# A change to a kernel

A Trainium2 kernel in Tile. Each change is traced through the code before it is run; then its result is given, and at the end why.

## The inputs

From the reference program:

~~~python
D_MODEL = 1024
BATCH = 1
SEQ = 128
DEPTH = 4
DEC_BATCH = 1
DEC_SEQ = 512
PAST_LEN = 128
GRID_W = 64
N_MIXERS = 4
N_FNET = (DEPTH + 3) // 4
N_ATTN = (DEPTH + 2) // 4
N_POOL = (DEPTH + 1) // 4
N_GMLP = DEPTH // 4
N_GROUPS = 4
GROUP_W = D_MODEL // N_GROUPS
HEAD_DIM = 128
N_Q_HEADS = D_MODEL // HEAD_DIM
N_KV_HEADS = 2
Q_PER_KV = N_Q_HEADS // N_KV_HEADS
Q_W = N_Q_HEADS * HEAD_DIM
KV_W = N_KV_HEADS * HEAD_DIM
QKV_W = Q_W + 2 * KV_W
Q_BLOCK = 128
ROPE_THETA = 10000.0
POOL_HALF = (1, 2, 4, 8)
CHUNK = 128
GMLP_W = 2 * D_MODEL
GMLP_GROUPS = 4
GMLP_GW = GMLP_W // GMLP_GROUPS
D_FF = ((8 * D_MODEL // 3 + 127) // 128) * 128
ALPHA = (2 * DEPTH) ** 0.25
BETA = (8 * DEPTH) ** -0.25
LN_EPS = 1e-6
kernel_name = "hybrid_diffusion_prefix_trunk_step"
F32 = jnp.float32
~~~

The reference program's inputs, by name, type and shape:

~~~text
x_prompt: float32 [1, 128, 1024]
x_sample: float32 [1, 512, 1024]
cache_k: float32 [1, 1, 128, 2, 128]
cache_v: float32 [1, 1, 128, 2, 128]
c: float32 [1, 1024]
c_ctx: float32 [1024]
w_mod: float32 [4, 1024, 6144]
b_mod: float32 [4, 6144]
ln_g: float32 [4, 2, 1024]
ln_b: float32 [4, 2, 1024]
ffn_w_up: float32 [4, 1024, 5632]
ffn_conv_w: float32 [4, 3, 2816]
ffn_conv_b: float32 [4, 2816]
ffn_w_down: float32 [4, 2816, 1024]
fnet_w_o: float32 [1, 1024, 1024]
attn_w_qkv: float32 [1, 1024, 1536]
attn_q_norm: float32 [1, 128]
attn_k_norm: float32 [1, 128]
attn_w_o: float32 [1, 1024, 1024]
pool_w: float32 [1, 4, 256, 256]
pool_scale: float32 [1, 1024]
gmlp_w_in: float32 [1, 1024, 4096]
gmlp_b_in: float32 [1, 4096]
gmlp_ln_g: float32 [1, 2048]
gmlp_ln_b: float32 [1, 2048]
gmlp_w_s: float32 [1, 4, 128, 128]
gmlp_b_s: float32 [1, 4, 128]
gmlp_w_o: float32 [1, 2048, 1024]
~~~

## The kernel

This version passes the check below.

~~~python
import math
from contextlib import ExitStack
import numpy as np
import concourse.bass as bass
import concourse.tile as tile
from concourse import mybir
F32 = mybir.dt.float32
F32R = mybir.dt.float32r
AF = mybir.ActivationFunctionType
ALU = mybir.AluOpType
AX = mybir.AxisListType
D = 1024
NK = 8
TS = 512
TP = 128
T = TS + TP
DEPTH = 4
DFF = 2816
NJ = DFF // 128
ALPHA = (2 * DEPTH) ** 0.25
EPS = 1e-6
EPS_POST = EPS / (ALPHA * ALPHA)
NQ = 8
NKV = 2
POOL_HALF = (1, 2, 4, 8)
NGRP = 4
GMW = 2 * D
HALVES = ((0, 256), (256, 640))
HW = 384
SEGS = (((0, 256, 0),), ((256, 512, 0), (512, 640, 1)))
FFN_CHUNKS = ((0, 7), (7, 14), (14, 22))
SKEW = 5
KEEP = 5
HSKEW = 8
VSKEW = 2
BAND_RANGE = ((0, 136), (120, 264), (248, 392), (376, 512), (512, 640))
BAND_KIND = (0, 1, 1, 2, 3)
LNT = 5
BG = 1.0
V_LNG = 0
V_LNB = V_LNG + DEPTH * 2 * NK
V_BMOD = V_LNB + DEPTH * 2 * NK
V_CW = V_BMOD + DEPTH * 48
V_CB = V_CW + DEPTH * 3 * NJ
V_PS = V_CB + DEPTH * NJ
V_BU = V_PS + NK
V_QG = V_BU + 16
V_KG = V_QG + 1
V_C = V_KG + 1
V_CC = V_C + NK
V_N = V_CC + NK
class Kern:
    def __init__(self, ctx, tc, a, upto=None, dbg=None):
        self.tc, self.nc, self.a = tc, tc.nc, a
        self.upto, self.dbg = upto, dbg
        self.n = 0
        P = lambda name, bufs, **kw: ctx.enter_context(tc.tile_pool(name=name, bufs=bufs, **kw))
        self.cp = P("cp", 1)
        self.actp = P("actp", 16)
        self.hlp = P("hlp", 6)
        self.rawp = P("rawp", 4)
        self.tmpp = P("tmpp", 7)
        self.smp = P("smp", 2)
        PS = bass.MemoryType.PSUM
        self.mmp = P("mmp", 4, space=PS)
        self.bcp = P("bcp", 3, space=PS)
        self.stp = P("stp", 1, space=PS)
    def nm(self, s):
        self.n += 1
        return f"{s}{self.n}"
    def act(self, shape=(128, 2, T), dt=F32R):
        return self.actp.tile(list(shape), dt, tag="act", name=self.nm("act"))
    def tmp(self, shape, dt=F32):
        return self.tmpp.tile(list(shape), dt, tag="tmp", name=self.nm("tmp"))
    def raw(self, shape):
        return self.rawp.tile(list(shape), F32, tag="raw", name=self.nm("raw"))
    def small(self, tag, shape, bufs=2):
        return self.smp.tile(list(shape), F32, tag=tag, name=self.nm(tag), bufs=bufs)
    def mm(self, shape=(128, 512)):
        return self.mmp.tile(list(shape), F32, tag="mm", name=self.nm("mm"))
    def bc(self, shape=(128, 512)):
        return self.bcp.tile(list(shape), F32, tag="bc", name=self.nm("bc"))
    def st(self, shape):
        return self.stp.tile(list(shape), F32, tag="st", name=self.nm("st"))
    def load(self, dst, src):
        self.nc.sync.dma_start(dst, src)
    def unit(self, src, shape, e=None):
        nc = self.nc
        r = self.raw(shape)
        self.load(r, src)
        hl = self.hlp.tile([128, 2] + list(shape[1:]), F32R, tag="hl", name=self.nm("hl"))
        nc.scalar.copy(hl[:, 0], r)
        (e or nc.vector).tensor_sub(hl[:, 1], r, hl[:, 0])
        return hl
    def split(self, dst, src):
        self.nc.scalar.copy(dst[:, 0], src)
        self.nc.vector.tensor_sub(dst[:, 1], src, dst[:, 0])
    def mm3(self, out, lhs, rhs, start, stop):
        t = self.nc.tensor
        t.matmul(out, lhs[0], rhs[0], start=start, stop=False)
        t.matmul(out, lhs[0], rhs[1], start=False, stop=False)
        t.matmul(out, lhs[1], rhs[0], start=False, stop=stop)
    def vec(self, col, n=1):
        return self.vecs[:, col:col + n]
    def consts(self):
        nc, a = self.nc, self.a
        cp = self.cp
        self.vecs = cp.tile([128, V_N], F32, name="vecs")
        self.load(self.vecs, a["vecs"])
        idt = self.raw([128, 128])
        self.load(idt, a["ident"])
        self.identr = cp.tile([128, 128], F32R, name="identr")
        nc.scalar.copy(self.identr, idt)
        self.ident = self.identr[:, :].bitcast(F32)
        self.onesD = cp.tile([128, 1], F32, name="onesD")
        nc.vector.memset(self.onesD, 1.0 / D)
        self.ones1 = cp.tile([128, 1], F32, name="ones1")
        nc.vector.memset(self.ones1, 1.0)
        self.onesH = cp.tile([128, 1], F32, name="onesH")
        nc.vector.memset(self.onesH, 1.0 / 128)
        self.mhalf = cp.tile([128, 8], F32, name="mhalf")
        nc.vector.memset(self.mhalf, -0.5)
        self.x = cp.tile([128, NK, T], F32, name="x")
        self.cond = cp.tile([128, NK, 2], F32, name="cond")
        nc.scalar.activation(self.cond[:, :, 0], self.vec(V_C, NK), AF.Silu)
        nc.scalar.activation(self.cond[:, :, 1], self.vec(V_CC, NK), AF.Silu)
        self.condr = cp.tile([128, NK, 4], F32R, name="condr")
        nc.scalar.copy(self.condr[:, :, 0:2], self.cond)
        nc.vector.tensor_sub(self.condr[:, :, 2:4], self.cond, self.condr[:, :, 0:2])
        self.sel = cp.tile([4, 2], F32, name="sel")
        nc.vector.tensor_add(self.sel, self.ident[0:4, 0:2], self.ident[0:4, 2:4])
        self.cbc = cp.tile([128, 2, D], F32, name="cbc")
        for g in range(2):
            for i in range(2):
                ps = self.mm()
                for k in range(4):
                    nc.tensor.matmul(ps[:, 128 * k:128 * k + 128], self.cond[:, 4 * i + k, g:g + 1].to_broadcast([128, 128]),
                                     self.ident, start=True, stop=True)
                nc.scalar.copy(self.cbc[:, g, 512 * i:512 * i + 512], ps)
        self.bgq, self.bgf = [], 0.0
        self.mod = [cp.tile([128, 6, NK, 2], F32, name=f"mod{i}") for i in range(DEPTH)]
    def mod_post(self, L, ft, n, ps):
        nc = self.nc
        ch, kt = divmod(ft, NK)
        dst = self.mod[L][:, ch, kt:kt + n, :]
        nc.vector.tensor_tensor(out=dst, in0=ps, in1=self.vec(V_BMOD + 48 * L + ft, n).unsqueeze(2)
                                .to_broadcast([128, n, 2]), op=ALU.add)
        if ch in (1, 4):
            nc.vector.tensor_scalar(out=dst, in0=dst, scalar1=1.0, scalar2=None, op0=ALU.add)
        elif ch in (2, 5):
            nc.vector.tensor_scalar(out=dst, in0=dst, scalar1=1.0 / ALPHA, scalar2=None, op0=ALU.mult)
    def mod_mv(self, fb):
        nc = self.nc
        us = [self.unit(self.a["wmod0"][fb, i], [128, 2, 512]) for i in range(4)]
        ps = self.mm([4, 512])
        for k in range(NK):
            for p in range(2):
                nc.tensor.matmul(ps, self.condr[:, k, :], us[k // 2][:, p, k % 2], start=(k == 0 and p == 0),
                                 stop=(k == NK - 1 and p == 1))
        sb = self.tmp([4, 512])
        nc.scalar.copy(sb, ps)
        pt = self.st([128, 4, 2])
        for i in range(4):
            nc.tensor.matmul(pt[:, i, :], sb[:, 128 * i:128 * i + 128], self.sel, start=True, stop=True)
        self.mod_post(0, 4 * fb, 4, pt)
    def mod_dve(self, L, f0, f1):
        nc = self.nc
        acc = self.small("macc", [128, f1 - f0, 2, 2], bufs=1)
        for f in range(f0, f1):
            r = self.raw([128, D])
            self.load(r, self.a["wmod"][L - 1, f])
            for i in range(2):
                sl = slice(512 * i, 512 * i + 512)
                for g in range(2):
                    nc.vector.scalar_tensor_tensor(out=self.bc(), in0=r[:, sl], scalar=1.0, in1=self.cbc[:, g, sl],
                                                   op0=ALU.mult, op1=ALU.mult, accum_out=acc[:, f - f0, g, i:i + 1])
                yield
        nc.vector.tensor_add(acc[:, :, :, 0], acc[:, :, :, 0], acc[:, :, :, 1])
        for f in range(f0, f1, NK):
            self.mod_post(L, f, NK, acc[:, f - f0:f - f0 + NK, :, 0])
    def bg(self, n):
        self.bgf += n
        n = int(self.bgf)
        self.bgf -= n
        while n > 0 and self.bgq:
            try:
                next(self.bgq[0])
                n -= 1
            except StopIteration:
                self.bgq.pop(0)
    def bg_all(self):
        while self.bgq:
            self.bg(100)
    def m(self, L, ch, kt, g):
        return self.mod[L][:, ch, kt, g:g + 1]
    def sums_new(self, half):
        w = HALVES[half][1] - HALVES[half][0]
        if w <= 256:
            t = self.tmp([128, 2, w])
            return t[:, 0], t[:, 1], []
        return self.tmp([128, w]), self.tmp([128, w]), []
    def sums_add(self, S, z, t=None, scale=None, bias=None, pool=True):
        nc = self.nc
        s1, s2, seen = S
        src, kw = (z, {}) if t is None else (t, dict(scale=scale, bias=bias))
        if not seen:
            nc.scalar.activation(s2, src, AF.Square, **kw)
            seen.extend([z, None, pool])
            return
        sq = self.small("lnt", [128, z.shape[1]], LNT)
        nc.scalar.activation(sq, src, AF.Square, **kw)
        nc.gpsimd.tensor_add(s1, z, seen[0] if seen[0] is not None else s1)
        self.sums_end(S)
        seen[0], seen[1] = None, sq
    def sums_end(self, S):
        if S[2][1] is not None:
            (self.nc.gpsimd if S[2][2] else self.nc.vector).tensor_add(S[1], S[1], S[2][1])
            S[2][1] = None
    def ln_stats(self, S, half, eps):
        nc, v = self.nc, self.nc.vector
        a, b = HALVES[half]
        nt = (b - a) // 128
        S[2][2] = False
        self.sums_end(S)
        st = self.st([128, 2, 3])
        for q in range(2):
            for t in range(nt):
                nc.tensor.matmul(st[:, q, t:t + 1], S[q][:, 128 * t:128 * t + 128], self.onesD, start=True, stop=True)
        cv = self.small("lnv", [128, 2, 3])
        w = self.small("lnw", [128, 3])
        n = slice(0, nt)
        v.tensor_copy(cv[:, 0, n], st[:, 0, n])
        nc.scalar.activation(w[:, n], st[:, 0, n], AF.Square)
        v.tensor_sub(w[:, n], st[:, 1, n], w[:, n])
        v.tensor_scalar(out=w[:, n], in0=w[:, n], scalar1=0.0, scalar2=eps, op0=ALU.max, op1=ALU.add)
        nc.gpsimd.tensor_tensor(out=cv[:, 1, n], in0=w[:, n], in1=self.mhalf[:, n], op=ALU.pow)
        out = []
        for i in range(2):
            ps = self.bc()
            for t in range(nt):
                nc.tensor.matmul(ps[:, 128 * t:128 * t + 128], cv[:, i, t:t + 1].to_broadcast([128, 128]), self.ident,
                                 start=True, stop=True)
            out.append(ps[:, 0:b - a])
        return out
    def ln1(self, MU, R, L, which, half, k, S=None):
        nc = self.nc
        a, b = HALVES[half]
        z = self.x[:, k, a:b]
        scale = self.vec(V_LNG + 16 * L + 8 * which + k)
        bias = self.vec(V_LNB + 16 * L + 8 * which + k)
        t = self.small("lnt", [128, b - a], LNT)
        nc.vector.tensor_sub(t, z, MU)
        nc.vector.tensor_mul(t, t, R)
        nc.scalar.activation(z, t, AF.Identity, scale=scale, bias=bias)
        if S is not None:
            self.sums_add(S, z, t, scale, bias, pool=False)
    def ln2(self, MU, R, L, ch, half, k, box):
        nc = self.nc
        a, b = HALVES[half]
        t = self.small("lnt", [128, b - a], LNT)
        nc.vector.tensor_sub(t, self.x[:, k, a:b], MU)
        nc.vector.tensor_mul(t, t, R)
        hf = box.get("hf")
        if hf is not None:
            dst = hf[k // 2][:, k % 2, a:b]
        elif half == 0:
            dst = box["h32"][:, k, :]
        else:
            dst = t
        for s0, s1, g in SEGS[half]:
            sl = slice(s0 - a, s1 - a)
            nc.scalar.activation(dst[:, sl], t[:, sl], AF.Identity, scale=self.m(L, ch + 1, k, g), bias=self.m(L, ch, k, g))
        if half == 1 and hf is None:
            h = box["h"][k]
            nc.scalar.copy(h[:, 0, a:b], t)
            (nc.gpsimd if k % 2 else nc.vector).tensor_sub(h[:, 1, a:b], t, h[:, 0, a:b])
    def late(self, box):
        a, b = HALVES[0]
        for k in range(NK):
            self.split(box["h"][k][:, :, a:b], box["h32"][:, k, :])
    def evac(self, ps, L, ch, m, half, gate=None):
        nc = self.nc
        a, _ = HALVES[half]
        for s0, s1, g in SEGS[half]:
            sc = self.m(L, ch, m, g) if gate is None else gate[:, m, g:g + 1]
            nc.vector.scalar_tensor_tensor(out=self.x[:, m, s0:s1], in0=ps[:, s0 - a:s1 - a], scalar=sc,
                                           in1=self.x[:, m, s0:s1], op0=ALU.mult, op1=ALU.add)
    def project(self, gs, units, L, ch, after):
        ws = {}
        for half in range(2):
            S = self.sums_new(half)
            a, b = HALVES[half]
            for m in (range(NK) if half == 0 else range(NK - 1, -1, -1)):
                if half == 0 or m < NK - KEEP:
                    ws[m] = units(m)
                ps = self.mm([128, b - a])
                n = len(gs)
                for i in range(n):
                    self.mm3(ps, ws[m](i), (gs[i][:, 0, a:b], gs[i][:, 1, a:b]), i == 0, i == n - 1)
                self.evac(ps, L, ch, m, half)
                self.sums_add(S, self.x[:, m, a:b])
            after(half, S)
    def new_h(self):
        return [self.act() for _ in range(NK)]
    def up_mm(self, hs, w, half):
        a, b = HALVES[half]
        ps = self.mm([128, b - a])
        for k in range(NK):
            self.mm3(ps, (w[:, 0, k], w[:, 1, k]), (hs[k][:, 0, a:b], hs[k][:, 1, a:b]), k == 0, k == NK - 1)
        return ps
    def up_mm32(self, h32, w):
        a, b = HALVES[0]
        ps = self.mm([128, b - a])
        for k in range(NK):
            self.nc.tensor.matmul(ps, w[:, k, :], h32[:, k, :], start=k == 0, stop=k == NK - 1)
        return ps
    def raw_unit(self, src, shape=(128, NK, 128)):
        r = self.raw(shape)
        self.load(r, src)
        return r
    def ffn_a(self, ap, ps, half):
        nc = self.nc
        if half == 0:
            nc.scalar.copy(ap[:, 1:257], ps)
        else:
            nc.scalar.copy(ap[:, 257:513], ps[:, 0:256])
            nc.scalar.copy(ap[:, 514:642], ps[:, 256:384])
    def ffn_g(self, L, j, ap, bA, bB):
        nc = self.nc
        cw = lambda i: self.vec(V_CW + (3 * L + i) * NJ + j)
        c = self.tmp([128, 641])
        nc.scalar.activation(c, ap[:, 0:641], AF.Identity, scale=cw(0), bias=self.vec(V_CB + L * NJ + j))
        for i in (1, 2):
            nc.vector.scalar_tensor_tensor(out=c, in0=ap[:, i:i + 641], scalar=cw(i), in1=c, op0=ALU.mult, op1=ALU.add)
        nc.scalar.activation(c, c, AF.Gelu_apprx_tanh)
        g = self.tmp([128, T])
        nc.vector.tensor_mul(g[:, 0:256], c[:, 0:256], bA)
        nc.vector.tensor_mul(g[:, 256:512], c[:, 256:512], bB[:, 0:256])
        nc.vector.tensor_mul(g[:, 512:640], c[:, 513:641], bB[:, 256:384])
        o = self.act()
        self.split(o, g)
        return o
    def pads(self, ap):
        for c in (0, 513, 642):
            self.nc.gpsimd.memset(ap[:, c:c + 1], 0.0)
    def ffn(self, L, box, side, after):
        nc, a = self.nc, self.a
        hs, h32 = box["h"], box["h32"]
        gs = {}
        def wu(i):
            return self.unit(a["wup"][L, i], [128, NK, 128])
        def skew():
            held = []
            for j in range(SKEW):
                t = self.act([128, T + 3 + 256], F32)
                self.pads(t)
                self.ffn_a(t, self.up_mm32(h32, self.raw_unit(a["wup"][L, 2 * j])), 0)
                nc.scalar.copy(t[:, T + 3:T + 259], self.up_mm32(h32, self.raw_unit(a["wup"][L, 2 * j + 1])))
                held.append(t)
            self.late(box)
            for j in range(SKEW):
                t = held[j]
                wa, wb = wu(2 * j), wu(2 * j + 1)
                self.ffn_a(t, self.up_mm(hs, wa, 1), 1)
                bB = self.up_mm(hs, wb, 1)
                gs[j] = self.ffn_g(L, j, t, t[:, T + 3:T + 259], bB)
        def up(j):
            wa, wb = wu(2 * j), wu(2 * j + 1)
            ap = self.tmp([128, T + 3])
            self.pads(ap)
            self.ffn_a(ap, self.up_mm(hs, wa, 0), 0)
            self.bg(BG)
            self.ffn_a(ap, self.up_mm(hs, wa, 1), 1)
            self.bg(BG)
            bA = self.up_mm(hs, wb, 0)
            self.bg(BG)
            bB = self.up_mm(hs, wb, 1)
            self.bg(BG)
            gs[j] = self.ffn_g(L, j, ap, bA, bB)
        def down_unit(k0, k1):
            def f(m):
                w = self.unit(a["wdn"][L, m, :, k0:k1, :], [128, k1 - k0, 128])
                return lambda i: (w[:, 0, i], w[:, 1, i])
            return f
        def down(k0, k1, last):
            us = down_unit(k0, k1)
            g = [gs[j] for j in range(k0, k1)]
            if last:
                self.project(g, us, L, 5, after)
                return
            for m in range(NK):
                w = us(m)
                for half in range(2):
                    x0, x1 = HALVES[half]
                    ps = self.mm([128, x1 - x0])
                    for i in range(k1 - k0):
                        self.mm3(ps, w(i), (g[i][:, 0, x0:x1], g[i][:, 1, x0:x1]), i == 0, i == k1 - k0 - 1)
                    self.evac(ps, L, 5, m, half)
                    self.bg(BG)
        pend = None
        for ci, (k0, k1) in enumerate(FFN_CHUNKS):
            if ci == 0:
                skew()
            for j in range(max(k0, SKEW), k1):
                up(j)
                side(j)
                if pend is not None and j == k0:
                    down(*pend, False)
                    pend = None
            pend = (k0, k1)
        self.bg_all()
        down(*pend, True)
    def boundary(self, L, which, box):
        def after(half, S):
            MU, R = self.ln_stats(S, half, EPS_POST)
            if L == DEPTH - 1 and which == 1:
                a, b = HALVES[half]
                for k in range(NK):
                    self.ln1(MU, R, L, which, half, k)
                    self.load(self.a["y"][:, k, a:b], self.x[:, k, a:b])
                return
            nL, ch = (L, 3) if which == 0 else (L + 1, 0)
            if half == 0:
                if which == 1 and nL == 2:
                    box["hf"] = [self.act([128, 2, T], F32) for _ in range(NK // 2)]
                else:
                    box["h"] = self.new_h()
                    box["h32"] = self.hlp.tile([128, NK, 256], F32, tag="hl", name=self.nm("h32"))
            S = self.sums_new(half)
            for k in range(NK):
                self.ln1(MU, R, L, which, half, k, S)
            MU, R = self.ln_stats(S, half, EPS)
            for k in range(NK):
                self.ln2(MU, R, nL, ch, half, k, box)
        return after
    def fnet(self, after):
        nc, a = self.nc, self.a
        xn = [[self.act([128, 5, 256]) for _ in range(2)] for _ in range(NGRP)]
        for t in range(5):
            xt = self.raw([128, D])
            self.load(xt, a["xtok"][:, t, :])
            bs = self.small("bs", [128, 2, 6])
            nc.vector.bn_stats(bs[:, 0, :], xt[:, 0:512])
            nc.vector.bn_stats(bs[:, 1, :], xt[:, 512:1024])
            mv = self.small("mv", [128, 2])
            nc.vector.bn_aggr(mv, bs)
            r = self.small("r0", [128, 2])
            nc.vector.tensor_scalar(out=r[:, 0:1], in0=mv[:, 1:2], scalar1=EPS, scalar2=None, op0=ALU.add)
            nc.gpsimd.tensor_tensor(out=r[:, 1:2], in0=r[:, 0:1], in1=self.mhalf[:, 0:1], op=ALU.pow)
            nc.vector.tensor_scalar(out=xt, in0=xt, scalar1=mv[:, 0:1], scalar2=r[:, 1:2],
                                    op0=ALU.subtract, op1=ALU.mult)
            for g in range(NGRP):
                nc.scalar.copy(xn[g][0][:, t, :], xt[:, 256 * g:256 * g + 256])
                nc.vector.tensor_sub(xn[g][1][:, t, :], xt[:, 256 * g:256 * g + 256], xn[g][0][:, t, :])
        F = [self.unit(a["dft_t"][:, 2 * i:2 * i + 2, :], [128, 2, 512]) for i in range(2)]
        Fp = self.unit(a["dft_p"], [128, 128])
        for fb in (2, 0, 3, 1):
            self.mod_mv(fb)
        CS = self.unit(a["dft_c"], [128, 2, 2, 256])
        self.load(self.x, a["xT"])
        o = []
        for g in range(NGRP):
            A = []
            for kt in range(2):
                k = 2 * g + kt
                sl = slice(128 * kt, 128 * kt + 128)
                ps = self.mm()
                for t in range(4):
                    self.mm3(ps, (xn[g][0][:, t, sl], xn[g][1][:, t, sl]),
                             (F[t // 2][:, 0, t % 2], F[t // 2][:, 1, t % 2]), t == 0, t == 3)
                pp = self.bc([128, 128])
                self.mm3(pp, (xn[g][0][:, 4, sl], xn[g][1][:, 4, sl]), (Fp[:, 0], Fp[:, 1]), True, True)
                at = self.tmp([128, T])
                sc = [self.m(0, 1, k, i) for i in range(2)]
                nc.scalar.activation(at[:, 0:257], ps[:, 0:257], AF.Identity, scale=sc[0])
                nc.scalar.activation(at[:, 257:322], pp[:, 0:65], AF.Identity, scale=sc[1])
                nc.scalar.activation(at[:, 322:577], ps[:, 257:512], AF.Identity, scale=sc[0])
                nc.scalar.activation(at[:, 577:640], pp[:, 65:128], AF.Identity, scale=sc[1])
                for c, gr, n in ((0, 0, TS), (257, 1, TP)):
                    nc.vector.scalar_tensor_tensor(out=at[:, c:c + 1], in0=self.m(0, 0, k, gr), scalar=math.sqrt(n),
                                                   in1=at[:, c:c + 1], op0=ALU.mult, op1=ALU.add)
                hl = self.act()
                self.split(hl, at)
                A.append(hl)
            for lt in range(2):
                ls = slice(128 * lt, 128 * lt + 128)
                out = self.tmp([128, T])
                P, Q = self.mm(), self.mm()
                for kt in range(2):
                    self.mm3(P[:, 0:322], (CS[:, 0, 0, kt, ls], CS[:, 1, 0, kt, ls]),
                             (A[kt][:, 0, 0:322], A[kt][:, 1, 0:322]), kt == 0, kt == 1)
                for kt in range(2):
                    self.mm3(Q[:, 0:318], (CS[:, 0, 1, kt, ls], CS[:, 1, 1, kt, ls]),
                             (A[kt][:, 0, 322:640], A[kt][:, 1, 322:640]), kt == 0, kt == 1)
                qs = self.small("lnt", [128, 318], LNT)
                nc.scalar.copy(qs, Q[:, 0:318])
                for base, n, p0, q0 in ((0, TS, 0, 0), (512, TP, 257, 255)):
                    h = n // 2
                    p1, q = P[:, p0 + 1:p0 + h], qs[:, q0:q0 + h - 1]
                    nc.scalar.copy(out[:, base:base + 1], P[:, p0:p0 + 1])
                    nc.scalar.copy(out[:, base + h:base + h + 1], P[:, p0 + h:p0 + h + 1])
                    nc.vector.tensor_sub(out[:, base + 1:base + h], p1, q)
                    nc.vector.tensor_add(out[:, base + h + 1:base + n][:, ::-1], p1, q)
                hl = self.act()
                self.split(hl, out)
                o.append(hl)
        for fb in range(4, 10):
            self.mod_mv(fb)
        def us(m):
            w = self.unit(a["wfo"][m], [128, NK, 128])
            return lambda i: (w[:, 0, i], w[:, 1, i])
        self.project(o, us, 0, 2, after)
    def attention(self, box, after):
        nc, a = self.nc, self.a
        hs, h32 = box["h"], box["h32"]
        kq = [self.act([128, 2, T], F32) for _ in range((NKV + NQ) // 2)]
        msq = self.smp.tile([128, NKV + NQ, 5], F32, tag="msq", name="msq", bufs=1)
        inv = self.smp.tile([128, NKV + NQ, 5], F32, tag="rq", name="rq", bufs=1)
        wi = lambda i: a["wqk"][NQ + i if i < NKV else i - NKV]
        dst = lambda i: kq[i // 2][:, i % 2, :]
        def head(i, half, ps):
            x0, x1 = HALVES[half]
            sq = self.tmp([128, HW])[:, 0:x1 - x0]
            nc.scalar.activation(sq, ps, AF.Square)
            nc.scalar.activation(dst(i)[:, x0:x1], ps, AF.Identity, scale=self.vec(V_KG if i < NKV else V_QG))
            n = (x1 - x0) // 128
            st = self.mm([128, 3])
            for t in range(n):
                nc.tensor.matmul(st[:, t:t + 1], sq[:, 128 * t:128 * t + 128], self.onesH, start=True, stop=True)
            nc.vector.tensor_scalar(out=msq[:, i, x0 // 128:x1 // 128], in0=st[:, 0:n], scalar1=EPS, scalar2=None,
                                    op0=ALU.add)
        def rope(x):
            t = self.tmp([128, TS])
            for p in (0, 32, 64, 96):
                q = p ^ 32
                self.load(t[p:p + 32, :], x[q:q + 32, 0:TS])
            nc.vector.tensor_mul(t, t, sin)
            nc.gpsimd.tensor_mul(x[:, 0:TS], x[:, 0:TS], cos)
            nc.vector.tensor_add(x[:, 0:TS], x[:, 0:TS], t)
        for i in range(HSKEW):
            head(i, 0, self.up_mm32(h32, self.raw_unit(wi(i))))
        self.late(box)
        for i in range(HSKEW):
            head(i, 1, self.up_mm(hs, self.unit(wi(i), [128, NK, 128]), 1))
        cos = self.tmp([128, TS])
        self.load(cos, a["cos"])
        sin = self.tmp([128, TS])
        self.load(sin, a["sin"])
        cr = self.raw([128, 2, 256])
        self.load(cr, a["cache"])
        K = []
        kp = self.small("kp", [128, 2, 128], 1)
        for kv in range(NKV):
            kr = dst(kv)
            r = inv[:, kv, :]
            nc.gpsimd.tensor_tensor(out=r, in0=msq[:, kv, :], in1=self.mhalf[:, 0:5], op=ALU.pow)
            R = [self.mm(), self.mm([128, 128])]
            for t in range(5):
                nc.tensor.matmul(R[t // 4][:, 128 * (t % 4):128 * (t % 4) + 128],
                                 r[:, t:t + 1].to_broadcast([128, 128]), self.ident, start=True, stop=True)
            nc.vector.tensor_mul(kr[:, 0:TS], kr[:, 0:TS], R[0])
            nc.vector.tensor_mul(kp[:, kv], kr[:, TS:T], R[1])
            self.load(a["new_k"][kv], kp[:, kv])
            rope(kr)
            hl = self.act()
            self.split(hl[:, :, 0:TS], kr[:, 0:TS])
            self.split(hl[:, :, TS:T], cr[:, 0, 128 * kv:128 * kv + 128])
            K.append(hl)
        V = [self.act([128, 5, 256]) for _ in range(2)]
        vp = self.small("vp", [128, 256], 1)
        wv = [self.unit(a["wv"][:, 4 * i:4 * i + 4, :], [128, 4, 256]) for i in range(2)]
        for t in range(5):
            ps = self.mm([128, 256])
            for k in range(NK):
                sl = slice(128 * t, 128 * t + 128)
                self.mm3(ps, (hs[k][:, 0, sl], hs[k][:, 1, sl]), (wv[k // 4][:, 0, k % 4], wv[k // 4][:, 1, k % 4]),
                         k == 0, k == NK - 1)
            if t < 4:
                nc.scalar.copy(V[0][:, t, :], ps)
                nc.vector.tensor_sub(V[1][:, t, :], ps, V[0][:, t, :])
            else:
                nc.scalar.copy(vp, ps)
                self.load(a["new_v"], vp)
        nc.scalar.copy(V[0][:, 4, :], cr[:, 1])
        nc.vector.tensor_sub(V[1][:, 4, :], cr[:, 1], V[0][:, 4, :])
        for i in range(NKV, NKV + NQ):
            if i >= HSKEW:
                w = self.unit(wi(i), [128, NK, 128])
                for half in range(2):
                    head(i, half, self.up_mm(hs, w, half))
            nc.gpsimd.tensor_tensor(out=inv[:, i, :], in0=msq[:, i, :], in1=self.mhalf[:, 0:5], op=ALU.pow)
            nc.vector.tensor_scalar(out=inv[:, i, :], in0=inv[:, i, :], scalar1=1.0 / math.sqrt(128.0), scalar2=None,
                                    op0=ALU.mult)
            rope(dst(i))
        def softmax(parts, c, p):
            n = len(parts)
            mx = self.small("mx", [128, 4], 4)
            sm = self.small("sm", [128, 4], 4)
            for i, s in enumerate(parts):
                nc.vector.reduce_max(mx[:, i:i + 1], s, axis=AX.X)
            if n > 1:
                nc.vector.tensor_max(mx[:, 0:1], mx[:, 0:1], mx[:, 1:2])
            nc.vector.tensor_scalar(out=mx[:, 3:4], in0=mx[:, 0:1], scalar1=c, scalar2=-1.0, op0=ALU.mult, op1=ALU.mult)
            o = 0
            for i, s in enumerate(parts):
                w = s.shape[1]
                nc.scalar.activation(p[:, o:o + w], s, AF.Exp, bias=mx[:, 3:4], scale=c, accum_out=sm[:, i:i + 1])
                o += w
            if n > 1:
                nc.vector.tensor_add(sm[:, 0:1], sm[:, 0:1], sm[:, 1:2])
            nc.vector.reciprocal(sm[:, 3:4], sm[:, 0:1])
            dg = self.small("dg", [128, 128])
            nc.vector.tensor_scalar(out=dg, in0=self.ident, scalar1=sm[:, 3:4], scalar2=None, op0=ALU.mult)
            return dg
        o = []
        for h in range(NQ):
            kv = h // (NQ // NKV)
            ks = slice(128 * kv, 128 * kv + 128)
            qh = dst(NKV + h)
            oh = self.act()
            self.split(oh[:, :, 0:TS], qh[:, 0:TS])
            sp = self.mm([128, 128])
            nc.tensor.matmul(sp, qh[:, TS:T], kp[:, kv], start=True, stop=True)
            p = self.tmp([128, T])
            dg = softmax([sp], inv[:, NKV + h, 4:5], p)
            T1 = self.bc([128, 128])
            nc.tensor.matmul(T1, p[:, 0:128], dg, start=True, stop=True)
            nc.scalar.copy(p[:, 128:256], T1)
            po = self.bc([128, 128])
            nc.tensor.matmul(po, vp[:, ks], p[:, 128:256], start=True, stop=True)
            nc.scalar.copy(oh[:, 0, TS:T], po)
            nc.vector.tensor_sub(oh[:, 1, TS:T], po, oh[:, 0, TS:T])
            for qp in range(2):
                pt = [self.act([128, 5, 256]) for _ in range(2)]
                for ti in range(2):
                    t = 2 * qp + ti
                    sl = slice(128 * t, 128 * t + 128)
                    s = [self.mm([128, 320]) for _ in range(2)]
                    for i in range(2):
                        self.mm3(s[i], (oh[:, 0, sl], oh[:, 1, sl]),
                                 (K[kv][:, 0, 320 * i:320 * i + 320], K[kv][:, 1, 320 * i:320 * i + 320]), True, True)
                    p = self.tmp([128, T])
                    dg = softmax(s, inv[:, NKV + h, t:t + 1], p)
                    qs = slice(128 * ti, 128 * ti + 128)
                    for k0, k1 in ((0, 4), (4, 5)):
                        Tp = self.bc([128, k1 - k0, 128])
                        for kt in range(k0, k1):
                            nc.tensor.matmul(Tp[:, kt - k0, :], p[:, 128 * kt:128 * kt + 128], dg, start=True, stop=True)
                        nc.scalar.copy(pt[0][:, k0:k1, qs], Tp)
                        nc.vector.tensor_sub(pt[1][:, k0:k1, qs], Tp, pt[0][:, k0:k1, qs])
                po = self.bc([128, 256])
                for kt in range(5):
                    self.mm3(po, (V[0][:, kt, ks], V[1][:, kt, ks]), (pt[0][:, kt, :], pt[1][:, kt, :]), kt == 0, kt == 4)
                os = slice(256 * qp, 256 * qp + 256)
                nc.scalar.copy(oh[:, 0, os], po)
                nc.vector.tensor_sub(oh[:, 1, os], po, oh[:, 0, os])
            o.append(oh)
        def us(m):
            w = self.unit(a["wao"][m], [128, NK, 128])
            return lambda i: (w[:, 0, i], w[:, 1, i])
        self.project(o, us, 1, 2, after)
    def pool(self, box, after):
        nc, a = self.nc, self.a
        hf = box["hf"]
        gate = self.smp.tile([128, NK, 2], F32, tag="pgate", name="pgate", bufs=1)
        nc.vector.tensor_tensor(out=gate, in0=self.mod[2][:, 2, :, :],
                                in1=self.vec(V_PS, NK).unsqueeze(2).to_broadcast([128, NK, 2]), op=ALU.mult)
        w = [self.raw_unit(a["wpool"][i], [128, 2, 2, 256]) for i in range(2)]
        u = [self.act([128, D], F32) for _ in range(5)]
        for ts in ((0, 1), (2, 3, 4)):
            for i in range(2):
                for t in ts:
                    ps = self.mm()
                    for gi in range(2):
                        for kt in range(2):
                            nc.tensor.matmul(ps[:, 256 * gi:256 * gi + 256], hf[2 * i + gi][:, kt, 128 * t:128 * t + 128],
                                             w[i][:, gi, kt, :], start=(gi == 0 and kt == 0), stop=(gi == 1 and kt == 1))
                    nc.scalar.copy(u[t][:, 512 * i:512 * i + 512], ps)
        zero = self.tmp([1, 512], F32R)
        nc.vector.tensor_scalar(out=zero, in0=self.cbc[0:1, 0, 0:512], scalar1=0.0, scalar2=None, op0=ALU.mult)
        band = [self.act([128, 2, 4, 144], F32) for _ in range(2)]
        for i in range(2):
            self.load(band[i], a["band"][i])
        for half in range(2):
            x0, x1 = HALVES[half]
            S = self.sums_new(half)
            for m in range(NK):
                ps = self.mm([128, x1 - x0])
                nc.tensor.matmul(ps, zero[:, 0:128], zero[:, 0:x1 - x0], start=True, stop=False)
                for t in range(5):
                    lo, hi = BAND_RANGE[t]
                    c0, c1 = max(lo, x0), min(hi, x1)
                    if c0 >= c1:
                        continue
                    off = 128 * t - 8
                    nc.tensor.matmul(ps[:, c0 - x0:c1 - x0], u[t][:, 128 * m:128 * m + 128],
                                     band[m // 4][:, (m // 2) % 2, BAND_KIND[t], c0 - off:c1 - off], start=False,
                                     stop=(t == 4 or BAND_RANGE[t + 1][0] >= x1))
                self.evac(ps, 2, 2, m, half, gate)
                self.sums_add(S, self.x[:, m, x0:x1])
            after(half, S)
    def gmlp(self, box, after):
        nc, a = self.nc, self.a
        hs, h32 = box["h"], box["h32"]
        v0 = [self.tmp([128, 5, 128]) for _ in range(2)]
        v = [None] + [self.act([128, 5, 256], F32) for _ in range(7)]
        def vt(f, t):
            return v0[f][:, t, :] if f < 2 else v[f // 2][:, t, 128 * (f % 2):128 * (f % 2) + 128]
        stats = self.tmp([128, 5, 9, 6])
        def v_post(fb, t, ps, bias):
            z = self.tmp([128, 512])
            nc.vector.tensor_add(z, ps, bias)
            for f, i, n in (((0, 0, 1), (1, 1, 1), (2, 2, 2)) if fb == 0 else ((4 * fb, 0, 2), (4 * fb + 2, 2, 2))):
                d = vt(f, t) if n == 1 else v[f // 2][:, t, :]
                nc.scalar.activation(d, z[:, 128 * i:128 * i + 128 * n], AF.Gelu_apprx_tanh)
                nc.vector.bn_stats(stats[:, t, (f + 2) // 2 if f > 1 else f, :], d)
        def v_bias(fb):
            bias = self.tmp([128, 512])
            self.load(bias, a["gbc"][:, 0, fb])
            return bias
        for fb in range(VSKEW):
            ps = [self.mm(), self.mm()]
            for i in range(4):
                w = self.raw_unit(a["wgv"][fb, i], [128, 2, 512])
                for k in (2 * i, 2 * i + 1):
                    for t in range(2):
                        nc.tensor.matmul(ps[t], h32[:, k, 128 * t:128 * t + 128], w[:, k % 2], start=k == 0, stop=k == NK - 1)
            bias = v_bias(fb)
            for t in range(2):
                v_post(fb, t, ps[t], bias)
        self.late(box)
        for fb in range(4):
            w = [self.unit(a["wgv"][fb, i], [128, 2, 512]) for i in range(4)]
            bias = v_bias(fb)
            for t in range(2 if fb < VSKEW else 0, 5):
                sl = slice(128 * t, 128 * t + 128)
                ps = self.mm()
                for k in range(NK):
                    self.mm3(ps, (hs[k][:, 0, sl], hs[k][:, 1, sl]), (w[k // 2][:, 0, k % 2], w[k // 2][:, 1, k % 2]),
                             k == 0, k == NK - 1)
                v_post(fb, t, ps, bias)
        mv = self.smp.tile([128, 5, 2], F32, tag="vmv", name="vmv", bufs=1)
        rv = self.smp.tile([128, 5], F32, tag="vrv", name="vrv", bufs=1)
        for t in range(5):
            nc.vector.bn_aggr(mv[:, t, :], stats[:, t])
        nc.vector.tensor_scalar(out=rv, in0=mv[:, :, 1], scalar1=EPS, scalar2=None, op0=ALU.add)
        rv2 = self.smp.tile([128, 5], F32, tag="vrv2", name="vrv2", bufs=1)
        nc.gpsimd.tensor_tensor(out=rv2, in0=rv, in1=self.mhalf[:, 0:5], op=ALU.pow)
        wsT = self.tmp([128, 4, 128])
        self.load(wsT, a["wsT"])
        bsb = self.tmp([128, 4, 128])
        self.load(bsb, a["bsb"])
        gs = []
        def chain(k0, k1, last):
            g = gs[k0:k1]
            def us2():
                box = {}
                def us(m):
                    if m % 2 == 0 or m // 2 not in box:
                        box[m // 2] = self.unit(a["wgo"][m // 2, :, :, k0:k1, :], [128, 2, k1 - k0, 128])
                    w = box[m // 2]
                    return lambda i: (w[:, 0, m % 2, i], w[:, 1, m % 2, i])
                return us
            us = us2()
            if last:
                self.project(g, us, 3, 2, after)
                return
            for m in range(NK):
                w = us(m)
                for half in range(2):
                    x0, x1 = HALVES[half]
                    ps = self.mm([128, x1 - x0])
                    for i in range(k1 - k0):
                        self.mm3(ps, w(i), (g[i][:, 0, x0:x1], g[i][:, 1, x0:x1]), i == 0, i == k1 - k0 - 1)
                    self.evac(ps, 3, 2, m, half)
        bounds = {1: (0, 1), 2: (1, 2), 4: (2, 4), 8: (4, 8), 12: (8, 12), 16: (12, 16)}
        for f in range(16):
            gr = f // 4
            if f % 2 == 0:
                if f % 4 == 0:
                    lg, lb = self.tmp([128, 512]), self.tmp([128, 512])
                    self.load(lg, a["gbc"][:, 1, gr])
                    self.load(lb, a["gbc"][:, 2, gr])
                cs = slice(256 * ((f // 2) % 2), 256 * ((f // 2) % 2) + 256)
                for t in range(5):
                    if f == 0:
                        parts = [(vt(i, t), slice(128 * i, 128 * i + 128)) for i in range(2)]
                    else:
                        parts = [(v[f // 2][:, t, :], cs)]
                    for x, c in parts:
                        nc.vector.scalar_tensor_tensor(out=x, in0=x, scalar=mv[:, t, 0:1], in1=lg[:, c],
                                                       op0=ALU.subtract, op1=ALU.mult)
                        nc.vector.scalar_tensor_tensor(out=x, in0=x, scalar=rv2[:, t:t + 1], in1=lb[:, c],
                                                       op0=ALU.mult, op1=ALU.add)
            wu = self.unit(a["wgu"][f], [128, NK, 128])
            u = self.tmp([128, T])
            for half in range(2):
                x0, x1 = HALVES[half]
                ps = self.up_mm(hs, wu, half)
                nc.scalar.activation(u[:, x0:x1], ps, AF.Gelu_apprx_tanh, bias=self.vec(V_BU + f))
            s1, s2 = self.mm([128, 4, 128]), self.mm([128, 1, 128])
            for t in range(5):
                dst = s1[:, t, :] if t < 4 else s2[:, 0, :]
                nc.tensor.matmul(dst, vt(f, t), wsT[:, gr, :], start=True, stop=True)
            g32 = self.tmp([128, 5, 128])
            nc.vector.tensor_tensor(out=g32[:, 0:4, :], in0=s1, in1=bsb[:, gr:gr + 1, :].to_broadcast([128, 4, 128]),
                                    op=ALU.add)
            nc.vector.tensor_tensor(out=g32[:, 4:5, :], in0=s2, in1=bsb[:, gr:gr + 1, :], op=ALU.add)
            gf = g32.rearrange("p a b -> p (a b)")
            nc.vector.tensor_mul(gf, gf, u)
            hl = self.act()
            self.split(hl, gf)
            gs.append(hl)
            if f + 1 in bounds:
                chain(*bounds[f + 1], f == 15)
    def dump(self):
        for k in range(NK):
            self.load(self.a["y"][:, k, :], self.x[:, k, :])
    def build(self):
        self.consts()
        prev = None
        for L in range(DEPTH):
            box = {}
            after = self.boundary(L, 0, box)
            if L == 0:
                self.fnet(after)
            else:
                [None, self.attention, self.pool, self.gmlp][L](prev, after)
            if self.upto == (L, 0):
                return self.dump()
            prev = {}
            nxt = L + 1
            def side(j, nxt=nxt, L=L):
                if L == 0 and j in (5, 6):
                    self.mod_mv(j + 5)
                if j == 6 and nxt < DEPTH:
                    self.bgq += [self.mod_dve(nxt, 16 * i, 16 * i + 16) for i in range(3)]
            self.ffn(L, box, side, self.boundary(L, 1, prev))
            if self.upto == (L, 1):
                return self.dump()
def _c(a):
    return np.ascontiguousarray(a)
def _fm(a):
    a = a.reshape(a.shape[:-1] + (a.shape[-1] // 128, 128))
    return np.moveaxis(a, -1, 0)
def _tables():
    f32 = np.float32
    t = {}
    def dft_seq(n):
        k = np.arange(n)
        ang = 2 * np.pi * (np.outer(k, k) % n) / n
        c, s = np.cos(ang) / np.sqrt(n), np.sin(ang) / np.sqrt(n)
        return np.concatenate([c[:, :n // 2 + 1], s[:, 1:n // 2]], 1)
    t["dft_t"] = dft_seq(512).reshape(4, 128, 512).transpose(1, 0, 2).astype(f32)
    t["dft_p"] = dft_seq(128).astype(f32)
    k = np.arange(256)
    ang = 2 * np.pi * (np.outer(k, k) % 256) / 256
    cs = np.stack([np.cos(ang), np.sin(ang)]) / 16.0
    t["dft_c"] = cs.reshape(2, 2, 128, 256).transpose(2, 0, 1, 3).astype(f32)
    t["ident"] = np.eye(128, dtype=f32)
    inv = (f32(10000.0) ** (-np.arange(32, dtype=f32) / f32(32))).astype(f32)
    pos = np.arange(512)
    row, col = (pos // 64).astype(f32), (pos % 64).astype(f32)
    cos, sin = np.zeros((128, 512)), np.zeros((128, 512))
    for d in range(128):
        h, r = divmod(d, 64)
        q, i = divmod(r, 32)
        a = ((row if h == 0 else col) * inv[i]).astype(f32).astype(np.float64)
        cos[d] = np.cos(a)
        sin[d] = (-1 if q == 0 else 1) * np.sin(a)
    t["cos"], t["sin"] = cos.astype(f32), sin.astype(f32)
    band = np.zeros((4, 4, 128, 144))
    for g, w in enumerate(POOL_HALF):
        for kind, (o, n) in enumerate(((0, 512), (128, 512), (384, 512), (0, 128))):
            for q in range(max(o - 8, 0), min(o + 136, n)):
                lo, hi = max(q - w, 0), min(q + w, n)
                for p in range(max(lo, o), min(hi, o + 128)):
                    band[g, kind, p - o, q - o + 8] = 1.0 / (hi - lo)
                if o <= q < o + 128:
                    band[g, kind, q - o, q - o + 8] -= 1.0
    t["band"] = band.reshape(2, 2, 4, 128, 144).transpose(0, 3, 1, 2, 4).astype(f32)
    return t
def _layout(i):
    f = {}
    x = np.concatenate([i["x_sample"][0], i["x_prompt"][0]], 0)
    f["xtok"] = x.reshape(5, 128, D).transpose(1, 0, 2)
    f["xT"] = x.T.reshape(NK, 128, T).transpose(1, 0, 2)
    cols = [_fm(i["ln_g"]).reshape(128, -1), _fm(i["ln_b"]).reshape(128, -1), _fm(i["b_mod"]).reshape(128, -1),
            _fm(i["ffn_conv_w"]).reshape(128, -1), _fm(i["ffn_conv_b"]).reshape(128, -1),
            _fm(i["pool_scale"][0]), _fm(i["gmlp_b_in"][0, :GMW]),
            i["attn_q_norm"][0][:, None], i["attn_k_norm"][0][:, None], _fm(i["c"][0]), _fm(i["c_ctx"])]
    f["vecs"] = np.concatenate(cols, 1)
    f["wmod0"] = i["w_mod"][0].reshape(4, 2, 128, 12, 512).transpose(3, 0, 2, 1, 4)
    f["wmod"] = i["w_mod"][1:].reshape(DEPTH - 1, D, 48, 128).transpose(0, 2, 3, 1)
    def wtiles(w):
        kk, mm = w.shape
        return w.reshape(kk // 128, 128, mm // 128, 128).transpose(2, 1, 0, 3)
    up = np.stack([wtiles(w) for w in i["ffn_w_up"]])
    f["wup"] = np.stack([up[:, :NJ], up[:, NJ:]], 2).reshape(DEPTH, 2 * NJ, 128, NK, 128)
    f["wdn"] = np.stack([wtiles(w) for w in i["ffn_w_down"]])
    f["wfo"] = wtiles(i["fnet_w_o"][0])
    f["wqk"] = wtiles(i["attn_w_qkv"][0][:, :1280])
    f["wv"] = i["attn_w_qkv"][0][:, 1280:].reshape(NK, 128, 256).transpose(1, 0, 2)
    f["wao"] = wtiles(i["attn_w_o"][0])
    ck = i["cache_k"][0, 0].transpose(2, 1, 0).reshape(128, 256)
    cv = i["cache_v"][0, 0].reshape(128, 256)
    f["cache"] = np.stack([ck, cv], 1)
    f["wpool"] = i["pool_w"][0].reshape(2, 2, 2, 128, 256).transpose(0, 3, 1, 2, 4)
    gw = i["gmlp_w_in"][0]
    f["wgu"] = wtiles(gw[:, :GMW])
    f["wgv"] = gw[:, GMW:].reshape(4, 2, 128, 4, 512).transpose(3, 0, 2, 1, 4)
    gb = np.stack([i["gmlp_b_in"][0, GMW:], i["gmlp_ln_g"][0], i["gmlp_ln_b"][0]]).reshape(3, 4, 512)
    f["gbc"] = np.broadcast_to(gb[None], (128, 3, 4, 512))
    f["wsT"] = i["gmlp_w_s"][0].transpose(2, 0, 1)
    f["bsb"] = np.broadcast_to(i["gmlp_b_s"][0][None], (128, 4, 128))
    f["wgo"] = i["gmlp_w_o"][0].reshape(16, 128, 4, 2, 128).transpose(2, 1, 3, 0, 4)
    f.update(_tables())
    return {k: _c(v) for k, v in f.items()}
_OUTS = {"y": (128, NK, T), "new_k": (2, 128, 128), "new_v": (128, 256)}
def kernel(**inputs):
    import concourse.bacc as _bacc
    from concourse.bass_utils import run_bass_kernel_spmd as _run
    ins = _layout({k: np.asarray(v) for k, v in inputs.items()})
    nc = _bacc.Bacc("TRN2", target_bir_lowering=False, num_devices=1)
    aps, arrays = {}, {}
    for n, v in ins.items():
        arrays[f"in_{n}"] = v
        aps[n] = nc.dram_tensor(f"in_{n}", v.shape, F32, kind="ExternalInput").ap()
    for n, s in _OUTS.items():
        aps[n] = nc.dram_tensor(f"out_{n}", s, F32, kind="ExternalOutput").ap()
    with tile.TileContext(nc) as tc, ExitStack() as ctx:
        Kern(ctx, tc, aps).build()
    r = _run(nc, [arrays], core_ids=[0]).results[0]
    y = np.asarray(r["out_y"]).transpose(2, 1, 0).reshape(T, D)
    new_k = np.asarray(r["out_new_k"]).transpose(2, 0, 1).reshape(1, 1, 128, 2, 128)
    new_v = np.asarray(r["out_new_v"]).reshape(1, 1, 128, 2, 128)
    return _c(y[TS:].reshape(1, TP, D)), _c(y[:TS].reshape(1, TS, D)), _c(new_k), _c(new_v)
~~~

## The check

Each version is built for the chip and then run in the instruction-level simulator with its race detector on. The run must end, and the outputs must be finite and agree with the reference within bounds. A version can fail by a data race, a semaphore race, a deadlock, NaN or inf, wrong values, a read of memory that it has not written, or a refusal by the build. The simulator fills memory that was never written with NaN and refuses most reads of bytes that still belong to an earlier tile. Tile gives a tile its slot at its first write; tiles of one tag take their slots in the order in which the code first writes them, while other ready work may be reordered; a deadlock over slots is found when the kernel is built. The race detector takes semaphore waits and drains, with what follows from them, as order. Queue order serves between TensorE's matmuls and transposes, except in the row-tile case below; on another engine it does not order a compute instruction's write after an earlier compute instruction's read, whatever the distance. It also counts as data races, when nothing orders them, two engines on one PSUM bank and 32-partition quadrant, reads included; two matmuls from different row tiles of one tiling mode into one bank and quadrant; and two Pool instructions in which different Q7 cores both read or both write the same 16 partitions, the cores being counted from each operand's start partition. A wait on an engine's compute instruction covers its earlier compute instructions. Most reads of SBUF or PSUM bytes last written under another tensor's name are refused, padding included.

## Change 1, to the kernel above

~~~diff
--- before.py
+++ after.py
@@ -54,12 +54,12 @@
         self.tc, self.nc, self.a = tc, tc.nc, a
         self.upto, self.dbg = upto, dbg
         self.n = 0
-        P = lambda name, bufs, **kw: ctx.enter_context(tc.tile_pool(name=name, bufs=bufs, **kw))
+        P = lambda name, bufs, **kw: ctx.enter_context(tc.tile_pool(name=name, bufs=bufs, reuse_waits="tile", **kw))
         self.cp = P("cp", 1)
         self.actp = P("actp", 16)
         self.hlp = P("hlp", 6)
         self.rawp = P("rawp", 4)
-        self.tmpp = P("tmpp", 7)
+        self.tmpp = P("tmpp", 5)
         self.smp = P("smp", 2)
         PS = bass.MemoryType.PSUM
         self.mmp = P("mmp", 4, space=PS)
@@ -137,6 +137,7 @@
                     nc.tensor.matmul(ps[:, 128 * k:128 * k + 128], self.cond[:, 4 * i + k, g:g + 1].to_broadcast([128, 128]),
                                      self.ident, start=True, stop=True)
                 nc.scalar.copy(self.cbc[:, g, 512 * i:512 * i + 512], ps)
+        self.aps = [cp.tile([128, T + 3], F32, name=f"ap{i}") for i in range(2)]
         self.bgq, self.bgf = [], 0.0
         self.mod = [cp.tile([128, 6, NK, 2], F32, name=f"mod{i}") for i in range(DEPTH)]
     def mod_post(self, L, ft, n, ps):
@@ -328,46 +329,51 @@
     def ffn_g(self, L, j, ap, bA, bB):
         nc = self.nc
         cw = lambda i: self.vec(V_CW + (3 * L + i) * NJ + j)
-        c = self.tmp([128, 641])
-        nc.scalar.activation(c, ap[:, 0:641], AF.Identity, scale=cw(0), bias=self.vec(V_CB + L * NJ + j))
-        for i in (1, 2):
-            nc.vector.scalar_tensor_tensor(out=c, in0=ap[:, i:i + 641], scalar=cw(i), in1=c, op0=ALU.mult, op1=ALU.add)
+        c = self.tmp([128, T])
+        segs = ((slice(0, 512), 0), (slice(512, 640), 513))
+        for sl, o in segs:
+            n = sl.stop - sl.start
+            nc.scalar.activation(c[:, sl], ap[:, o:o + n], AF.Identity, scale=cw(0), bias=self.vec(V_CB + L * NJ + j))
+            for i in (1, 2):
+                nc.vector.scalar_tensor_tensor(out=c[:, sl], in0=ap[:, o + i:o + i + n], scalar=cw(i), in1=c[:, sl],
+                                               op0=ALU.mult, op1=ALU.add)
         nc.scalar.activation(c, c, AF.Gelu_apprx_tanh)
         g = self.tmp([128, T])
         nc.vector.tensor_mul(g[:, 0:256], c[:, 0:256], bA)
-        nc.vector.tensor_mul(g[:, 256:512], c[:, 256:512], bB[:, 0:256])
-        nc.vector.tensor_mul(g[:, 512:640], c[:, 513:641], bB[:, 256:384])
+        nc.vector.tensor_mul(g[:, 256:640], c[:, 256:640], bB)
         o = self.act()
         self.split(o, g)
         return o
-    def pads(self, ap):
-        for c in (0, 513, 642):
-            self.nc.gpsimd.memset(ap[:, c:c + 1], 0.0)
+    def pads(self):
+        for ap in self.aps:
+            for c in (0, 513, 642):
+                self.nc.gpsimd.memset(ap[:, c:c + 1], 0.0)
     def ffn(self, L, box, side, after):
         nc, a = self.nc, self.a
         hs, h32 = box["h"], box["h32"]
         gs = {}
+        self.pads()
         def wu(i):
             return self.unit(a["wup"][L, i], [128, NK, 128])
         def skew():
             held = []
             for j in range(SKEW):
-                t = self.act([128, T + 3 + 256], F32)
-                self.pads(t)
-                self.ffn_a(t, self.up_mm32(h32, self.raw_unit(a["wup"][L, 2 * j])), 0)
-                nc.scalar.copy(t[:, T + 3:T + 259], self.up_mm32(h32, self.raw_unit(a["wup"][L, 2 * j + 1])))
+                t = self.act([128, 2, 256], F32)
+                for q in range(2):
+                    nc.scalar.copy(t[:, q], self.up_mm32(h32, self.raw_unit(a["wup"][L, 2 * j + q])))
                 held.append(t)
             self.late(box)
             for j in range(SKEW):
                 t = held[j]
                 wa, wb = wu(2 * j), wu(2 * j + 1)
-                self.ffn_a(t, self.up_mm(hs, wa, 1), 1)
+                ap = self.aps[j % 2]
+                self.ffn_a(ap, t[:, 0], 0)
+                self.ffn_a(ap, self.up_mm(hs, wa, 1), 1)
                 bB = self.up_mm(hs, wb, 1)
-                gs[j] = self.ffn_g(L, j, t, t[:, T + 3:T + 259], bB)
+                gs[j] = self.ffn_g(L, j, ap, t[:, 1], bB)
         def up(j):
             wa, wb = wu(2 * j), wu(2 * j + 1)
-            ap = self.tmp([128, T + 3])
-            self.pads(ap)
+            ap = self.aps[j % 2]
             self.ffn_a(ap, self.up_mm(hs, wa, 0), 0)
             self.bg(BG)
             self.ffn_a(ap, self.up_mm(hs, wa, 1), 1)
@@ -702,7 +708,7 @@
     def gmlp(self, box, after):
         nc, a = self.nc, self.a
         hs, h32 = box["h"], box["h32"]
-        v0 = [self.tmp([128, 5, 128]) for _ in range(2)]
+        v0 = [t[:, 0:T].rearrange("p (t f) -> p t f", t=5) for t in self.aps]
         v = [None] + [self.act([128, 5, 256], F32) for _ in range(7)]
         def vt(f, t):
             return v0[f][:, t, :] if f < 2 else v[f // 2][:, t, 128 * (f % 2):128 * (f % 2) + 128]
~~~

### Trace

**Step 1. Hunks in order.**
- Pool lambda: every pool gets `reuse_waits="tile"`. `tmpp` goes from 7 to 5 slots (tag tmp).
- `consts`: two persistent tiles `ap0`, `ap1` of [128, 643] F32 in `cp`.
- `ffn_g`: `c` becomes [128, 640] and is filled in two segments. The `g` products merge to 0:256 and 256:640.
- `pads`: memsets columns 0, 513 and 642 of both `aps`, once per `ffn`.
- `skew`: held tiles are [128, 2, 256] F32 under tag act, and `ap = self.aps[j % 2]` is filled from them.
- `up`: uses `self.aps[j % 2]` and no tmp tile.
- `gmlp`: `v0` becomes 5x128 views of `aps`, columns 0:640.

**Step 2. Space.** Before, tmp was 7 slots of at most 2572 bytes plus padding. Now the largest tmp tile is 640 floats (`stats` is 270, sums are 512), so 5 x 2560, and `aps` adds 2 x 2572 plus the same padding. The total does not grow. Held tiles need 2048 bytes inside act slots of 5120.

**Step 3. Convolution indices.** Segment 0 has o=0 and n=512. It reads `ap` 0:512, 1:513 and 2:514, where column 0 is the left pad and 513 the right pad. Segment 1 has o=513 and n=128. It reads 513:641, 514:642 and 515:643, with pads 513 and 642. The old code computed the same sums with a junk column 512, and prompt output 513:641 of `c` is now 512:640. `c[:, 0:512]` and `c[:, 512:640]` cover the full Gelu read, so no NaN enters. `bB` is [128, 384], which matches `c[:, 256:640]`. In both products only one input can be PSUM, which VectorE allows.

**Step 4. Do the pads survive?** `ffn_a` writes 1:257, 257:513 and 514:642, and never 0, 513 or 642. The gmlp views write columns 0:640, which destroys 0 and 513. `ffn(3)` then begins with `self.pads()`, traced after every gmlp access. Those memsets are write-after-read against the `vt` matmuls and are tracked on the same tiles. For L=0 the memsets come before the first `ffn_g`. Column 642 is also rewritten each layer. The pads are right in every layer.

**Step 5. Two shared `aps` across j.** Skew uses 0,1,0,1,0 for j=0..4, and `up(5)` takes ap1. The j=2 copy into ap0 must follow the j=0 VectorE reads of `ap[:, o+i:...]` and the ScalarE read. These are ordinary accesses to one tile, so the dependency hook emits the waits. Values are consumed in trace order. Can this close a cycle with PSUM? `up` holds `bA` and `bB` of the four mm slots while `ffn_g(j)` waits for its own `ap`. The next j on the same `ap` waits for this `ffn_g`, never the reverse, so there is no cycle.

**Step 6. Skew operands.** Both halves `t[:, 0]` and `t[:, 1]` are written by ScalarE copies from [128, 256] PSUM tiles, q=0 from `wup[L, 2*j]` and q=1 from `2*j+1`, as before. `ffn_a(ap, t[:, 0], 0)` reads SBUF, which is legal. Act count: h 8 + held 5 = 13. `gs[0]` takes the 14th slot, and later results find freed held tiles. The count of act tiles is unchanged.

**Step 7. gmlp views.** 640 = 5 x 128, so the rearrange keeps offset 128t+f. `v_post` writes every (f,t) for f=0,1: t=0,1 in the early pass and t=2,3,4 in the later one. Readers use the same `ap0` and `ap1` names. The earlier `ffn(2)` reads are ordered before those writes by tracking. The matmul stationary slice is [128,128] at unit step.

**Step 8. Five tmp slots outside gmlp.** `ffn` needs `c` and `g` (2), plus `sb` in `mod_mv` (3). `project` with `boundary` needs at most 2 sums plus 2 new ones, the new ones written after `ln_stats` has consumed the old; with `zero` in `pool` that is 5 even counted loosely. Attention has `cos`, `sin`, `sq` and the rope `t`, 4. `fnet` has `at` or `out`. The early gmlp part holds `stats`, `bias` and `z`, and two more slots allow prefetch. All fit.

**Step 9. Five tmp slots in the gmlp loop.** Before f=0, `stats` is released after `bn_aggr`. Then `wsT`, `bsb`, `lg` and `lb` take 4 slots and `u` takes the fifth. `g32`, written before `gf*u` reads `u`, is a sixth live tile if code order is kept. The old peak was 7: `v0[1]`, `wsT`, `bsb`, `lg`, `lb`, `u`, `g32`, since `v0[0]` was already dead. Removing v0 therefore leaves 6, not 5. Does this stop the build?

What keeps `lg` and `lb` alive at that point is only the f=2 normalisation, `scalar_tensor_tensor` on `v[1][:, t, :]` with `cs` 256:512. Its inputs are `v[1]` (complete), `mv`, `rv2`, `lg` and `lb`. It writes in place and needs no new slot of any tag. It is thus ready work while `g32`'s first write is blocked, and ready work may be reordered. The tag order constrains only first writes of tmp tiles. After those STTs `lg` and `lb` are released and `g32(0)` gets a slot.

**Step 10. Middle and last groups.** At f=3 the live set is `wsT`, `bsb`, `u`, `g32`. `lg(4)` takes the fifth slot and `lb(4)` waits until `u` or `g32` of f=3 dies in `split`. That split needs an act slot: hs 8, `v[2..7]` 6 and `gs[2]` make 15, so `gs[3]` fits as the 16th. At f=4, `u(4)` is the fifth tile and `g32(4)` waits for `lg` and `lb`, whose last readers are the f=6 STTs on `v[3]`, again ready. f=8 with `v[5]` at f=10 and f=12 with `v[7]` at f=14 repeat this. `s1` and `s2` hold two mm slots while `g32` waits, but no STT needs PSUM, so this adds no cycle. At f=15 `wsT` and `bsb` die before the projection's sums are first written.

**Step 11. `reuse_waits="tile"`.** The implementation of this option is not printed. Nothing shown establishes a lost wait.

**Step 12. New neighbours.** The Pool memsets all start at partition 0 on 128 partitions, so each Q7 core keeps its own share. No PSUM tile is added, and no matmul tile position changes.

**Step 13. Weighing.** Values, pads and space hold. The riskiest place is `g32`'s first write with five slots. It is closed by the readiness of the f+2 statements `scalar=mv[:, t, 0:1], in1=lg[:, c]` and `in1=lb[:, c]`, which release both tiles. The forecast is a pass; if that reordering does not happen, the failure would be a slot deadlock at build.

Verdict before the run: it passes the check (chance of passing: 66 in 100).

### Result

The version passed the check.

## Why change 1 passed

A near version deadlocked:

~~~text
DeadlockException: Deadlock detected!
Tile tmp388_2208 (needed by I-2209, InstActivation from kernel.py::336) is waiting for a slot of tag 'tmp' of pool 'tmpp' (bufs=5); all of that tag's slots are held by tmp357_2004, tmp362_2029, tmp367_2054, tmp372_2079, tmp377_2104.
Tile mm413_2387 (needed by I-2388, InstMatmult from kernel.py::100) is waiting for a slot of tag 'mm' of pool 'mmp' (bufs=4); all of that tag's slots are held by mm387_2183, mm396_2260, mm404_2310, mm405_2337.
[cut]
~~~

From that version to this one:

~~~diff
--- before.py
+++ after.py
@@ -55,5 +55,5 @@
         self.upto, self.dbg = upto, dbg
         self.n = 0
-        P = lambda name, bufs, **kw: ctx.enter_context(tc.tile_pool(name=name, bufs=bufs, **kw))
+        P = lambda name, bufs, **kw: ctx.enter_context(tc.tile_pool(name=name, bufs=bufs, reuse_waits="tile", **kw))
         self.cp = P("cp", 1)
         self.actp = P("actp", 16)
@@ -359,5 +359,5 @@
             held = []
             for j in range(SKEW):
-                t = self.tmp([128, 2, 256], F32)
+                t = self.act([128, 2, 256], F32)
                 for q in range(2):
                     nc.scalar.copy(t[:, q], self.up_mm32(h32, self.raw_unit(a["wup"][L, 2 * j + q])))
~~~

The easiest place to break is the skew prologue of `ffn`. It keeps SKEW = 5 `held` tiles alive while `ffn_g` needs two fresh tmp tiles, `c` and `g`, and `tmpp` now has 5 slots. The line that keeps it right is `t = self.act([128, 2, 256], F32)`.

The near version took them from `self.tmp`. Its message lists all five tmp slots held by tmp357, tmp362, tmp367, tmp372 and tmp377. The name step of 5 matches one trip of the first loop: the tile, two raws and two mms. Counting on from tmp377, four names finish that trip, two `wu` units take four more and two `up_mm` tiles are mm386 and mm387, so the waiting tmp388 is `c` of `ffn_g(0)`. `held[0]` is last read as `bA` in `nc.vector.tensor_mul(g[:, 0:256], c[:, 0:256], bA)`, which needs `c`, so no slot can free. The full mm tag, with mm387 as `bB` of j=0, follows from that.

Under act the count is 8 `h` + 5 held = 13, `gs[0]` makes 14 of 16, and each `ffn_g` lets its held tile go. `c` and `g` then find tmp slots. The rule comes from the check's text and the message: a first write needs a slot, and when all of that tag's slots are held for readers behind that write it is a deadlock. `reuse_waits="tile"` also differs, but the listed holders already explain the cycle; its effect alone is not run.

On a chip. No chip run of this version is shown, and a pass in the simulator leaves that open.

The trace in hindsight. The forecast was right. Step 6 decided it: held tiles under act, 13 then 14 of 16, with step 8's count of `c` and `g` in tmp. The trace did not rank this place as the risk; step 13 named `g32` instead. One detail of step 10 is false: `u` of f=3 does not die in `split` but one statement earlier, at `nc.vector.tensor_mul(gf, gf, u)`, so `lb(4)` need not wait for that split or its act slot; the verdict does not change. The gmlp count recomputes: `wsT`, `bsb`, `lg`, `lb`, `u`, `g32` are six for five slots, and the f=2 statements free `lg` and `lb`. The pass settles that the build found a way through there, though no run isolates that reordering. Step 11 rested on the unprinted implementation of `reuse_waits="tile"`; the result shows only that this version passes with it.

To carry over. When a change cuts a tag's slots, count the tiles that a prologue holds across a loop under that tag, and check that slots remain for the temporaries their own last reader needs first.
